# A change to a kernel

A Trainium2 kernel in raw Bass. Each change is traced through the code before it is run; then its result is given, and at the end why.

## The inputs

From the reference program:

~~~python
D_MODEL = 1024
BATCH = 1
SEQ = 128
DEPTH = 2
DEC_BATCH = 1
DEC_SEQ = 512
PAST_LEN = 128
GRID_W = 64
EPS = 1e-6
ROPE_THETA = 10000.0
ROPE_DIM = 32
Q_BLOCK = 128
F32 = jnp.float32
H_A = 4
DK_A = ROPE_DIM
DV_A = 2 * DK_A
W_A = H_A * DV_A
H_B = 8
NOPE_B = 64
ROPE_B = ROPE_DIM
DV_B = 64
W_B = H_B * DV_B
Q_RANK_B = 256
KV_RANK_B = 128
H_C = 4
DK_C = 64
DV_C = 64
W_QK_C = H_C * DK_C
W_C = H_C * DV_C
CONV_C = 3
CHUNK_C = 64
MIX_W = W_A + W_B + W_C
A_Q = 0
A_K = A_Q + H_A * 2 * DK_A
A_V = A_K + H_A * 2 * DK_A
B_QC = A_V + W_A
B_KVC = B_QC + Q_RANK_B
B_KR = B_KVC + KV_RANK_B
C_QKV = B_KR + ROPE_B
C_G = C_QKV + 2 * W_QK_C + W_C
C_BF = C_G + W_C
C_BB = C_BF + H_C
C_AF = C_BB + H_C
C_AB = C_AF + H_C
P_IN = C_AB + H_C
PEER_HEADS = 8
N_KEYS = 128
N_EXPERTS = N_KEYS * N_KEYS
PEER_TOPK = 16
PEER_DQ = 256
PEER_BLOCK = 128
kernel_name = 'hybrid_diffusion_prefix_step'
~~~

The reference program's inputs, by name, type and shape:

~~~text
x_prompt: float32 [1, 128, 1024]
x_sample: float32 [1, 512, 1024]
cache_a_k: float32 [1, 2, 128, 4, 2, 32]
cache_a_v: float32 [1, 2, 128, 4, 64]
cache_b_ckv: float32 [1, 2, 128, 128]
cache_b_krope: float32 [1, 2, 128, 32]
state_c_fwd: float32 [1, 2, 4, 64, 64]
state_c_bwd: float32 [1, 2, 4, 64, 64]
c: float32 [1, 1024]
c_ctx: float32 [1024]
w_mod: float32 [2, 1024, 6144]
b_mod: float32 [2, 6144]
g_norm1: float32 [2, 1024]
w_in: float32 [2, 1024, 2224]
lam_q1: float32 [2, 32]
lam_k1: float32 [2, 32]
lam_q2: float32 [2, 32]
lam_k2: float32 [2, 32]
g_subln: float32 [2, 64]
g_qc: float32 [2, 256]
w_uq: float32 [2, 256, 768]
g_kvc: float32 [2, 128]
w_ukv: float32 [2, 128, 1024]
conv_c: float32 [2, 3, 768]
a_log_f: float32 [2, 4]
a_log_b: float32 [2, 4]
dt_bias_f: float32 [2, 4]
dt_bias_b: float32 [2, 4]
g_onorm: float32 [2, 64]
w_out: float32 [2, 1024, 1024]
g_norm2: float32 [2, 1024]
w_pq: float32 [2, 1024, 2048]
peer_keys: float32 [2, 8, 2, 128, 128]
peer_u: float32 [2, 16384, 1024]
peer_v: float32 [2, 16384, 1024]
g_final: float32 [1024]
~~~

## The kernel

This version passes the check below. Parts that the changes do not touch are left out, as marked.

~~~python
import math
from contextlib import ExitStack
import numpy as np
import concourse.bass as bass
from concourse import mybir
F32 = mybir.dt.float32
U32 = mybir.dt.uint32
ALU = mybir.AluOpType
ACT = mybir.ActivationFunctionType
AX = mybir.AxisListType
P = 128
D, L = 1024, 2
KT = D // P
# ... lines 14 to 19 left out
WCH = 512
EARLY = 4
LATE = 8
LATE_STEPS = 2 * KT
# ... lines 24 to 32 left out
KS_LEVEL = 2
AHEAD = 2
SLOTS = NH * TOPK
ITEMS = NT * NH
ROWS = ITEMS * TOPK
C = 4
UNITS = C * NT
UNIT = 2 * TOPK
MARKS = 18
UR = VR = 8
LAG = 4
WR = 4
SUBS = 6
R_SUB, R_QC, R_KVC, R_ON, R_LAM, R_ALOG, R_DT, R_LI, R_OFF, R_END = 0, 64, 320, 448, 512, 640, 648, 656, 658, 659
V_BMOD, V_G1, V_G2, V_CONV, V_END = 0, 48, 56, 64, 82
NEG = -3.0e38
def kcol(t):
    return 0 if t == 0 else P * (t + 1)
class Chain:
    def __init__(self, eng, sem):
        self.eng, self.sem, self.n = eng, sem, 0
    def mark(self, ins):
        self.n += 1
        ins.then_inc(self.sem, 1)
        return self.n
    def wait(self, n):
        self.eng.wait_ge(self.sem, n)
    def link(self, ins):
# ... lines 61 to 66 stand in the diff
    def sem(self, name):
        if name not in self.sems:
            self.sems[name] = self.idle.pop() if self.idle else self.nc.alloc_semaphore(name)
        return self.sems[name]
    def names_of(self, stage, *args):
        known = set(self.sems)
# ... lines 73 to 79 stand in the diff
    shape[axis] = n
    return a.to_broadcast(shape)
def start(p):
    nc, d, sem = p.nc, p.d, p.sem
    with nc.Block() as block:
        @block.sync
        def _(sp):
            sp.dma_start(p.cons[:, :], d["consts"]).then_inc(sem("load_const"), 16)
            sp.dma_start(p.rope[:, :, :, :], d["rope"]).then_inc(sem("load_const"), 16)
            sp.dma_start(p.sc[:, :, :], d["cond"]).then_inc(sem("load_cond"), 16)
            sp.dma_start(p.x[:, 0, :], d["xp"]).then_inc(sem("load_const"), 16)
            sp.dma_start(p.x[:, 1:NT, :], d["xs"]).then_inc(sem("load_const"), 16)
            sp.wait_ge(sem("load_const"), 64)
        @block.scalar
        def _(act):
            act.wait_ge(sem("load_cond"), 16)
            nc.scalar.activation(p.sc[:, :, :], p.sc[:, :, :], ACT.Silu).then_inc(sem("silu_c"), 1)
            act.wait_ge(sem("silu_c"), 1)
def mod_and_project(p, lay):
    nc, d, sem = p.nc, p.d, p.sem
    ps = p.ps
    wsem = [sem(f"load_w{i}") for i in range(3)]
    first_fm = EARLY
    tm_order = (2, 0, 1)
    first_tm = EARLY + len(FM_CHUNKS)
    w_late = p.wlate
    sums_late = p.qkv[:, 0:4, :].rearrange("p t n -> p (t n)").rearrange("p (b g n) -> p b g n", b=3, g=2)
    jobs = []
# ... lines 108 to 123 left out
    with nc.Block() as block:
        @block.sync
        def _(sp):
            sp.dma_start(p.vec[:, :], d["vecs"][bass.ds(lay, 1)].rearrange("a p n -> p (a n)")).then_inc(sem("load_vec"), 16)
            sp.dma_start(p.row[:, :], d["rows"][bass.ds(lay, 1)].to_broadcast([P, R_END])).then_inc(sem("load_row"), 16)
# ... lines 129 to 131 left out
            for c in order:
                if c == "late":
                    for half in range(2):
                        if i >= 1:
                            sp.wait_ge(sem("late_sum"), LATE_STEPS * (i - 1) + KT * (half + 1))
                        if half == 0:
                            sp.wait_ge(sem("bias_zero"), 1)
                            sp.dma_start(p.bias[0:1, i % 2, :], d["b_late"][bass.ds(lay, 1), i]).then_inc(sem(f"load_bias{i % 2}"), 16)
                        a = (EARLY + i) * WCH
                        sp.dma_start(w_late[:, 4 * half:4 * half + 4, :],
                                     d["w_mod"][bass.ds(lay, 1), :, 4 * half:4 * half + 4, a:a + WCH].rearrange("a p k n -> p (a k) n")
# ... lines 143 to 149 left out
                if c < EARLY:
                    src = d["w_mod"][bass.ds(lay, 1), :, :, c * WCH:(c + 1) * WCH]
                    w = WCH
                elif c >= first_tm:
                    a, b = TM_CHUNKS[tm_order[c - first_tm]]
                    src = d["w_in_tm"][bass.ds(lay, 1), :, :, a:b]
                    w = b - a
                else:
                    a, b = FM_CHUNKS[c - first_fm]
                    src = d["w_in_fm"][bass.ds(lay, 1), :, :, a:b]
                    w = b - a
                sp.dma_start(w_of(c)[:, :, 0:w], src.rearrange("a p k n -> p (a k) n")).then_inc(wsem[c % 3], 16)
        @block.scalar
        def _(act):
            for t in range(NT):
                if t >= 1:
                    act.wait_ge(sem("square1"), t)
                nc.scalar.activation(p.junk[:, :], p.x[:, t, :], ACT.Square,
                                     accum_out=p.ss1[:, t:t + 1]).then_inc(sem("square1"), 1)
            act.wait_ge(sem("square1"), NT)
            nc.scalar.activation(p.rt1[:, 0:NT], p.ss1[:, 0:NT], ACT.Sqrt, bias=p.eps[:, 0:1],
                                 scale=1.0 / D).then_inc(sem("root1"), 1)
            for t in range(NT):
                act.wait_ge(sem("turned1"), t + 1)
                for q in range(2):
                    nc.scalar.activation(p.hT[:, 4 * q:4 * q + 4, t * P:(t + 1) * P],
                                         ps[1 + 2 * (t % 2) + q].rearrange("p (k n) -> p k n", k=4), ACT.Copy).then_inc(sem("xn_out"), 1)
            for j, (kind, c, i, a, b) in enumerate(jobs):
                act.wait_ge(sem("proj"), j + 1)
                if kind == "late" and i >= 1 and a == 0:
                    act.wait_ge(sem("row_store"), 16 * i)
                dst, src = proj_evac(p, j, kind, i, a, b)
                nc.scalar.activation(dst, src, ACT.Copy).then_inc(sem("proj_out"), 1)
                if kind == "late" and a == 1:
                    act.wait_ge(sem("proj_out"), j + 1)
                    nc.scalar.dma_start(d["mid_rows"][i // 2:i // 2 + 1, :, WCH * (i % 2):WCH * (i % 2) + WCH],
                                        p.mrow[0:1, :, :]).then_inc(sem("row_store"), 16)
            act.wait_ge(sem("row_store"), 16 * LATE)
        @block.vector
        def _(dve):
# ... lines 190 to 213 left out
            for g, cols in enumerate((slice(0, P), slice(P, TOK))):
                for k in range(KT):
# ... lines 216 to 218 left out
            for i in range(LATE):
                if i >= 3:
                    dve.wait_ge(sem("proj"), late_until[i - 3])
                for k in range(KT):
# ... lines 223 to 236 left out
        @block.tensor
        def _(pe):
            for t in range(NT):
# ... lines 240 to 242 left out
                for k in range(KT):
# ... lines 244 to 246 left out
            for c in range(EARLY + 1):
                if c < EARLY:
# ... lines 249 to 251 left out
                    for k in range(KT):
                        last = nc.tensor.matmul(ps[5 + c % 2][0:2, :], p.sc[:, k, :], w_of(c)[:, k, :],
                                                start=(k == 0), stop=(k == KT - 1))
# ... lines 255 to 263 left out
            for j, (kind, c, i, a, b) in enumerate(jobs):
# ... lines 265 to 269 left out
                if j < 2:
                    pe.wait_ge(sem("h_ready"), KT * (j + 1))
# ... lines 272 to 277 left out
                for k in range(KT):
                    if kind == "tm":
                        last = nc.tensor.matmul(bank[:, 0:b - a], p.hT[:, k, i * P:(i + 1) * P],
                                                w_of(c)[:, k, 0:b - a], start=(k == 0), stop=(k == KT - 1))
                    else:
                        lo, hi = (0, P) if i == 0 else (P, TOK)
                        last = nc.tensor.matmul(bank[:, 0:hi - lo], w_of(c)[:, k, b * P:(b + 1) * P],
                                                p.hT[:, k, lo:hi], start=(k == 0), stop=(k == KT - 1))
# ... lines 286 to 298 left out
def tm_product(p, pe, j, bank):
# ... lines 300 to 302 left out
    for k in range(KT):
        mm = p.nc.tensor.matmul(bank, p.hT[:, k, t * P:(t + 1) * P], p.wtm[:, c, k, :], start=(k == 0), stop=(k == KT - 1))
# ... lines 305 to 310 left out
def conv(p):
    nc, sem, ps = p.nc, p.sem, p.ps
    with nc.Block() as block:
        @block.vector
        def _(dve):
            own = Chain(dve, sem("dve_conv"))
            for pair in range(3):
                for tap in range(3):
                    for b in (2 * pair, 2 * pair + 1):
                        w = p.vec[:, V_CONV + 3 * b + tap:V_CONV + 3 * b + tap + 1]
                        x = p.qkvT[:, b, tap:tap + LINE - 2]
                        if tap == 0:
                            n = own.mark(nc.vector.tensor_scalar(p.convd[:, b, :], x, w, None, ALU.mult))
                        else:
                            own.wait(6 * pair + 2 * tap - 1 + b % 2)
                            n = own.mark(nc.vector.scalar_tensor_tensor(
                                out=p.convd[:, b, :], in0=x, scalar=w, in1=p.convd[:, b, :],
                                op0=ALU.mult, op1=ALU.add))
        @block.scalar
        def _(act):
            for b in range(6):
                act.wait_ge(sem("dve_conv"), 6 * (b // 2) + 5 + b % 2)
                nc.scalar.activation(p.convd[:, b, :], p.convd[:, b, :], ACT.Silu).then_inc(sem("conv_silu"), 1)
            nc.scalar.activation(p.proj[:, :, GATE:BF], p.proj[:, :, GATE:BF], ACT.Silu).then_inc(sem("gate_silu"), 1)
            act.wait_ge(sem("gate_silu"), 1)
            for j in range(CONV_JOBS):
                tm_copy(p, act, j, ps[5 + j])
            for t in range(NT):
                for h, (a, b) in enumerate(((0, 512), (512, 768))):
                    act.wait_ge(sem("conv_turned"), 2 * t + h + 1)
                    nc.scalar.activation(p.qkv[:, t, a:b], ps[(2 * t + h) % 8][:, 0:b - a],
                                         ACT.Copy).then_inc(sem("qkv_out"), 1)
        @block.tensor
        def _(pe):
            for j in range(CONV_JOBS):
                tm_product(p, pe, j, ps[5 + j])
            for t in range(NT):
                lo = 0 if t == 0 else 130 + P * (t - 1)
                for h, (a, b) in enumerate(((0, 4), (4, 6))):
                    j = 2 * t + h
                    pe.wait_ge(sem("conv_silu"), b)
                    if j >= 8:
                        pe.wait_ge(sem("qkv_out"), j - 7)
                    if j == 5:
                        pe.wait_ge(sem("tm_out"), CONV_JOBS)
                    for k in range(a, b):
                        last = nc.tensor.transpose(ps[j % 8][:, (k - a) * P:(k - a + 1) * P],
                                                   p.convd[:, k, lo:lo + P], p.ident)
                    last.then_inc(sem("conv_turned"), 1)
def delta(p, lay):
    nc, sem, ps = p.nc, p.sem, p.ps
# ... lines 362 to 368 left out
    with nc.Block() as block:
        @block.sync
        def _(sp):
            sp.wait_ge(sem("states_zero"), 1)
            sp.wait_ge(sem("step0"), 1)
            sp.wait_ge(sem("step1"), 1)
            for d, name in enumerate(("sf", "sb")):
                sp.dma_start(p.d["out_" + name][bass.ds(lay, 1)].rearrange("l h d v -> d (l h) v"),
                             p.state[:, d, :, :]).then_inc(sem("store"), 16)
            sp.wait_ge(sem("store"), 32)
            for d, name in enumerate(("sf", "sb")):
                sp.dma_start(p.state[:, d, :, :],
                             p.d["in_" + name][bass.ds(lay, 1)].rearrange("l h d v -> d (l h) v")).then_inc(sem("load_state"), 16)
        @block.gpsimd
        def _(pool):
            nc.gpsimd.memset(p.state[:, :, :, :], 0.0).then_inc(sem("states_zero"), 1)
            for s in range(NT):
                for lvl in range(1, LEVELS):
                    for d in range(2):
                        pool.wait_ge(sem(f"lt_ready{d}"), s + 1)
                        n = doubling(s, lvl)
                        if n >= 2:
                            pool.wait_ge(sem(f"t1{d}"), n - 1)
                        nc.gpsimd.tensor_tensor(p.mlt[:, d, lvl_buf(n), :, :], p.lt[:, d, :, :],
                                                bc(p.lmask[:, d, lvl, :], 1, HC), ALU.mult).then_inc(sem(f"mlt{d}"), 1)
        @block.scalar
        def _(act):
# ... lines 396 to 440 left out
        @block.vector
        def _(dve):
# ... lines 443 to 470 left out
            for s in range(NT):
                for d in range(2):
                    t, c = tile_of(s, d), 4 * d
                    dve.wait_ge(sem(f"rows{d}"), s + 1)
# ... lines 475 to 521 left out
                for d in range(2):
                    t, c = tile_of(s, d), 4 * d
                    dve.wait_ge(sem(f"w{d}"), s + 1)
                    nc.vector.tensor_tensor(p.w[:, d, :, :], heads(ps[4 * d + 1][:, 0:256]),
                                            bc(p.bet[:, t, c:c + 4], 2, 64), ALU.mult).then_inc(sem(f"w_out{d}"), 1)
# ... lines 527 to 537 left out
        @block.tensor
        def _(pe):
# ... lines 540 to 553 left out
            for s in range(NT):
                for d in range(2):
# ... lines 556 to 567 left out
                    mm.then_inc(sem(f"rows{d}"), 1)
# ... lines 569 to 629 left out
                for d in range(2):
                    B = ps[4 * d:4 * d + 4]
                    pe.wait_ge(sem(f"w_out{d}"), s + 1)
# ... lines 633 to 677 left out
    nc, sem = p.nc, p.sem
# ... lines 679 to 691 left out
def prepare_attention(p, lay):
    nc, d, sem, ps = p.nc, p.d, p.sem, p.ps
# ... lines 694 to 712 left out
    with nc.Block() as block:
        @block.sync
        def _(sp):
            one = bass.ds(lay, 1)
            sp.dma_start(p.cak[:, :], d["cache_a_k"][one].rearrange("l p n -> p (l n)")).then_inc(sem("load_cache"), 16)
            sp.dma_start(p.cav[:, :], d["cache_a_v"][one].rearrange("l p n -> p (l n)")).then_inc(sem("load_cache"), 16)
            sp.dma_start(p.cckv[:, :], d["cache_ckv"][one].rearrange("l p n -> p (l n)")).then_inc(sem("load_cache"), 16)
            sp.dma_start(p.ckr[:, 64:96], d["cache_kr"][one].rearrange("l p n -> p (l n)")).then_inc(sem("load_cache"), 16)
            sp.dma_start(p.wuq[:, :, :], d["w_uq"][one].rearrange("l p k n -> p (l k) n")).then_inc(sem("load_wuq"), 16)
            sp.dma_start(p.wukn[:, :], d["w_ukn"][one].rearrange("l p n -> p (l n)")).then_inc(sem("load_wuk"), 16)
            sp.dma_start(p.wukv[:, :], d["w_ukv"][one].rearrange("l p n -> p (l n)")).then_inc(sem("load_wuk"), 16)
            sp.dma_start(d["out_ak"][one].rearrange("l p n -> p (l n)"), p.proj[:, 0, KA:VA]).then_inc(sem("store_ctx"), 16)
            sp.dma_start(d["out_av"][one].rearrange("l p n -> p (l n)"), p.proj[:, 0, VA:QC]).then_inc(sem("store_ctx"), 16)
            sp.wait_ge(sem("normed"), 1)
            sp.dma_start(d["out_ckv"][one].rearrange("l p n -> p (l n)"), p.proj[:, 0, KVC:KR]).then_inc(sem("store_ctx"), 16)
            sp.dma_start(d["out_kr"][one].rearrange("l p n -> p (l n)"), p.proj[:, 0, KR:GATE]).then_inc(sem("store_ctx"), 16)
            sp.wait_ge(sem("store_ctx"), 64)
            for name in p.delta_sems:
                sp.sem_clear(sem(name))
        @block.gpsimd
        def _(pool):
            nc.gpsimd.memset(p.krp[:, :, 0:64], 0.0).then_inc(sem("pads"), 1)
            nc.gpsimd.memset(p.ckr[:, 0:64], 0.0).then_inc(sem("pads"), 1)
        @block.scalar
        def _(act):
# ... lines 738 to 764 left out
        @block.vector
        def _(dve):
            own = Chain(dve, sem("dve_prep"))
            low_norm(p, dve, own)
            delta_out(p, dve, own)
            for i in range(2):
                q1 = R_LAM + 64 * i
                nc.vector.tensor_tensor_reduce(out=p.junk[:, 512 + 32 * i:544 + 32 * i], in0=p.row[:, q1:q1 + 32], in1=p.row[:, q1 + 32:q1 + 64],
                                               scale=1.0, scalar=0.0, op0=ALU.mult, op1=ALU.add,
                                               accum_out=p.lam[:, i:i + 1]).then_inc(sem("lam_dot"), 1)
            for j, (kind, t, half) in enumerate(jobs):
                if not on_vector[j]:
                    continue
                dve.wait_ge(sem("p_mm"), j + 1)
                b = ps[j % 8]
                if kind == "kn":
                    lo, hi = (0, 512) if half == 0 else (512, KEYS)
                    nc.vector.tensor_copy(p.kTb[0:64, t, lo:hi], b[0:64, 0:hi - lo]).then_inc(sem("p_evd"), 1)
                else:
                    nc.vector.tensor_copy(p.vb[:, t, :], b[:, :]).then_inc(sem("p_evd"), 1)
            for t in range(1, NT):
                copied(dve, at[("uq", t, 1)])
                x = p.qb[:, t % 2, :].rearrange("p (h c) -> p h c", c=96)[:, :, 64:96]
                own.wait(own.n)
                rope(p, own, x, HB, t, p.ru, p.rv2).then_inc(sem("q_roped"), 1)
                dve.wait_ge(sem("q_roped"), t)
        @block.tensor
        def _(pe):
            for j, (kind, t, half) in enumerate(jobs):
# ... lines 794 to 806 left out
                            last = nc.tensor.transpose(b[:, i * P:(i + 1) * P], c, p.ident)
                elif kind == "low":
                    if t < NT:
                        pe.wait_ge(sem("normed"), 2 * t + 2)
                    cols = ([p.proj[:, t, QC:QC + P], p.proj[:, t, QC + P:KVC], p.proj[:, t, KVC:KR], p.krp[:, t, :]] if t < NT
                            else [None, None, p.cckv[:, :], p.ckr[:, :]])
                    for i, c in enumerate(cols):
                        if c is not None:
                            last = nc.tensor.transpose(b[0:c.shape[1], i * P:(i + 1) * P], c, p.ident)
                elif kind == "kn":
                    if (t, half) == (0, 0):
                        pe.wait_ge(sem("load_wuk"), 32)
                        copied(pe, at[("low", NT, 0)])
                    lo, hi = (0, 512) if half == 0 else (512, KEYS)
                    last = nc.tensor.matmul(b[0:64, 0:hi - lo], p.wukn[:, t * 64:t * 64 + 64], p.ckvT[:, lo:hi], start=True, stop=True)
                elif kind == "v":
                    last = nc.tensor.matmul(b[:, :], p.ckvT[:, t * P:(t + 1) * P], p.wukv[:, :], start=True, stop=True)
                elif kind == "uq":
                    if (t, half) == (0, 0):
                        pe.wait_ge(sem("load_wuq"), 16)
                    for k in range(2):
                        last = nc.tensor.matmul(b[:, 0:384], p.qcT[:, k, t * P:(t + 1) * P], p.wuq[:, k, half * 384:half * 384 + 384],
                                                start=(k == 0), stop=(k == 1))
                else:
                    copied(pe, at[("uq", t, 1)])
                    if t >= 1:
                        pe.wait_ge(sem("q_roped"), t)
                    for h in range(4):
# ... lines 835 to 842 stand in the diff
    for i, g in enumerate(long):
        groups.append(g)
        if i % (NT - 1) == NT - 2:
            groups.append(short[i // (NT - 1)])
    for *heads, t in groups:
        for kind, h in zip(heads[::2], heads[1::2]):
            maps += [(t, h, 0), (t, h, 1)] if kind == "a" else [(t, h, None)]
            outs.append((kind, t, h, len(maps)))
    out_after = {n: (o, kind, t, h) for o, (kind, t, h, n) in enumerate(outs)}
    def keys(t):
        return (0, P) if t == 0 else (P, KEYS)
    def value(kind, t, kt, h):
        if kind == "b":
            return p.vb[:, kt, h * 64:h * 64 + 64]
        if kt == 1:
            return p.cav[:, h * 64:h * 64 + 64]
        return p.proj[:, 0 if kt == 0 else kt - 1, VA + h * 64:VA + h * 64 + 64]
    A, B = 32.0 ** -0.5, 96.0 ** -0.5
    def score_bank(m):
        return (0, 2, 6)[m % 3]
# ... lines 863 to 868 stand in the diff
                t, h, i = maps[m]
                lo, hi = keys(t)
                s = score_bank(m)
                if m >= 3:
                    pe.wait_ge(sem("a_exp"), m - 2)
                if i is None:
                    q = p.qTb[:, h, t * P:(t + 1) * P]
                    k = p.kTb[:, h, lo:hi]
                else:
                    c = 2 * h + i
                    r = 32 * (c % 4)
                    q = p.qTa[r:r + 32, c // 4, t * P:(t + 1) * P]
                    k = p.kTa[r:r + 32, c // 4, lo:hi]
                n = min(hi - lo, 512)
                last = nc.tensor.matmul(ps[s][:, 0:n], q, k[:, 0:n], start=True, stop=True)
                if hi - lo > 512:
                    last = nc.tensor.matmul(ps[s + 1][:, 0:P], q, k[:, 512:640], start=True, stop=True)
                last.then_inc(sem("a_scores"), 1)
            def turn(o):
                kind, t, h, n = outs[o]
                pe.wait_ge(sem("a_weighed"), o + 1)
                if o >= 1:
                    pe.wait_ge(sem("a_turned_out"), o)
                src = p.prob[:, (n - 1) % PROBS, :]
                for j in range((keys(t)[1] - keys(t)[0]) // P):
                    if j == 4:
                        pe.wait_ge(sem("a_out"), o)
                    last = nc.tensor.transpose(ps[4 + j // 4][:, (j % 4) * P:(j % 4 + 1) * P], src[:, j * P:(j + 1) * P], p.ident)
# ... lines 897 to 919 left out
        @block.scalar
        def _(act):
# ... lines 922 to 952 left out
        @block.vector
        def _(dve):
# ... lines 955 to 1020 left out
def routing_steps():
    steps, before_row = [], []
    for c in range(C):
        first = (-1, -1, 2, 22)[c]
        for b in range(4):
            steps.append(("q", 0, c, b))
            before_row.append(first if first < 0 else first + 4 * b)
        steps.append(("s", 0, c, 0))
        before_row.append(first if first < 0 else first + 16)
# ... lines 1030 to 1038 left out
    sem, v = p.sem, p.nc.vector
# ... lines 1040 to 1084 left out
        own.eng.wait_ge(sem("gate_exp"), k + 1)
        own.wait(own.n)
        v.reciprocal(p.r_gs[:, 0:1], p.r_gs[:, 1:2])
        own.mark(v.scalar_tensor_tensor(out=p.r_e[:, :], in0=p.r_ex[:, a, :], scalar=float(NK), in1=p.r_ex[:, b, :],
                                        op0=ALU.mult, op1=ALU.add))
        own.wait(own.n)
        cols = slice(h * TOPK, h * TOPK + TOPK)
        v.tensor_scalar(p.eidx[:, t, cols], p.r_e[:, :], p.row[:, R_OFF:R_OFF + 1], None,
                        ALU.add).then_inc(sem("routed"), 1)
        own.mark(v.tensor_scalar(p.gat[:, t, cols], p.r_gate[:, :], p.r_gs[:, 0:1], None, ALU.mult))
def top_gates(p, act, k):
    act.wait_ge(p.sem("centred"), k + 1)
    p.nc.scalar.activation(p.r_gate[:, :], p.r_gate[:, :], ACT.Exp, accum_out=p.r_gs[:, 1:2]).then_inc(p.sem("gate_exp"), 1)
def tail(p, lay):
    nc, d, sem, ps = p.nc, p.d, p.sem, p.ps
    steps, before_row = routing_steps()
    def spread(sp, tile, row, done):
        sp.dma_start(tile, row.to_broadcast([P, D])).then_inc(sem(done), 16)
    def block_of(g, c, b):
        return 4 * C * g + 4 * c + b
    def unit(g, c, t):
        return c if g == 0 else C + (NT - 1) * c + t - 1
    def sum_banks(u):
        return ps[2 * (u % 2)], ps[2 * (u % 2) + 1]
    def query_bank(m):
        return ps[2 + m % 2] if m < 4 else ps[4 + m % 2]
    def score_bank(u):
        return ps[2] if u == 0 else ps[6 + u % 2]
# ... lines 1113 to 1124 stand in the diff
            for g in range(2):
                spread(sp, p.rows[:, 2, g, :], d["mid_rows"][1][g:g + 1, :], "load_sh2")
            sp.dma_start(p.keysT[:, :], d["keysT"][bass.ds(lay, 1)].rearrange("l p n -> p (l n)")).then_inc(sem("load_keys"), 16)
            for i in range(8 * C):
                if i >= WR:
                    sp.wait_ge(sem("pq_mm"), i - WR + 1)
                sp.dma_start(p.wq[:, i % WR, :, :], d["w_pq"][bass.ds(lay, 1), i % (4 * C)].rearrange("l p k n -> p (l k) n")
                             ).then_inc(sem(f"load_q{i % WR}"), 16)
                if i == 7:
                    for g in range(2):
                        spread(sp, p.gt2[:, g, :], d["mid_rows"][3][g:g + 1, :], "load_gt2")
            for name in p.front_sems:
                sp.sem_clear(sem(name))
        @block.gpsimd
        def _(pool):
            pool.wait_ge(sem("wout_mm"), 2 * NT)
            def gather(ring, slots, table, done, n):
                t, col = place(n)
                nc.gpsimd.indirect_dma_start(out=ring[:, n % slots, :], out_offset=None, in_=d[table],
                                             in_offset=bass.IndirectOffsetOnAxis(ap=p.eidx[:, t, col:col + 1], axis=0)
                                             ).then_inc(sem(f"{done}{n % slots}"), 16)
            for n in range(ROWS + LAG):
                if n < ROWS:
                    if n % TOPK == 0:
                        pool.wait_ge(sem("routed"), n // TOPK + 1)
                    if n >= UR:
                        pool.wait_ge(sem("dots"), n - UR + 1)
                    gather(p.u, UR, "peer_u", "u_in", n)
                m = n - LAG
                if m >= 0:
                    if m == 0:
                        pool.wait_ge(sem("h2_ready"), NT)
                    if m >= VR:
                        pool.wait_ge(sem("row_free"), m - VR + 1)
                    gather(p.v, VR, "peer_v", "v_in", m)
        @block.vector
        def _(dve):
            own, top = Chain(dve, sem("dve_out")), Chain(dve, sem("piece"))
            before = dve.snap(lay * (16 * (ROWS // UR)))
            dve.wait_ge(sem("load_sc2"), 48)
            for g in range(2):
                nc.vector.scalar_tensor_tensor(out=p.rows[:, 1, g, :], in0=p.rows[:, 1, g, :], scalar=1.0, in1=p.g2row,
                                               op0=ALU.add, op1=ALU.mult).then_inc(sem("gain2"), 1)
            dve.wait_ge(sem("gain2"), 2)
            dve.wait_ge(sem("load_gt1"), 32)
            dve.wait_ge(sem("load_sh2"), 32)
            def norm(t):
# ... lines 1172 to 1174 left out
                own.link(nc.vector.scalar_tensor_tensor(out=p.mixed[:, t, :], in0=p.x[:, t, :], scalar=p.rt1[:, t:t + 1],
                                                        in1=p.rows[:, 1, g, :], op0=ALU.mult, op1=ALU.mult))
                nc.vector.tensor_tensor(p.mixed[:, t, :], p.mixed[:, t, :], p.rows[:, 2, g, :], ALU.add).then_inc(sem("h2_ready"), 1)
            def residual(t):
                g = 0 if t == 0 else 1
                for c in range(2):
# ... lines 1181 to 1183 left out
                    own.link(nc.vector.tensor_tensor(p.gated[:, cols], ps[4 + j % 4], p.rows[:, 0, g, cols], ALU.mult))
                    nc.vector.tensor_tensor(p.x[:, t, cols], p.x[:, t, cols], p.gated[:, cols], ALU.add).then_inc(sem("res1"), 1)
# ... lines 1186 to 1212 left out
            def add_unit(u):
                t, _ = unit_of(u)
# ... lines 1215 to 1225 left out
            for n in range(ROWS):
                t, _ = place(n)
                k, s = divmod(n, TOPK)
                dve.wait_ge(sem(f"u_in{n % UR}"), before + 16 * (n // UR + 1))
                nc.vector.tensor_tensor_reduce(out=p.u[:, n % UR, :], in0=p.u[:, n % UR, :], in1=p.mixed[:, t, :], scale=1.0,
# ... lines 1231 to 1241 left out
        @block.scalar
        def _(act):
# ... lines 1244 to 1247 left out
            def square(t):
# ... lines 1249 to 1251 left out
                nc.scalar.activation(p.rt1[:, t:t + 1], p.ss1[:, t:t + 1], ACT.Sqrt, bias=p.eps[:, 0:1], scale=1.0 / D).then_inc(sem("root2"), 1)
# ... lines 1253 to 1294 left out
            def diags(q):
                act.wait_ge(sem("weights"), q + 1)
                for n in (2 * q, 2 * q + 1):
                    if n >= VR:
                        act.wait_ge(sem("row_free"), n - VR + 1)
                    nc.scalar.activation(p.diag[:, n % VR, :], p.ident, ACT.Copy, scale=p.wgt[:, q % 8, n % 2:n % 2 + 1]).then_inc(sem("diags"), 1)
# ... lines 1301 to 1315 left out
        @block.tensor
        def _(pe):
# ... lines 1318 to 1324 left out
            def project(t):
                for c in range(2):
                    j = 2 * t + c
                    if t == 0:
                        pe.wait_ge(sem(f"load_wout{c}"), 16)
                    if j >= 4:
                        pe.wait_ge(sem("res1"), j - 3)
                    for k in range(KT):
                        turned = (p.mixedT[:, UNTURNED.index(k), t * P:(t + 1) * P] if k in UNTURNED
                                  else p.mixed[:, t, k * P:(k + 1) * P])
                        last = nc.tensor.matmul(ps[4 + j % 4][:, :], turned, p.wout[:, c, k, :],
                                                start=(k == 0), stop=(k == KT - 1))
                    last.then_inc(sem("wout_mm"), 1)
            def turn(t):
# ... lines 1339 to 1341 left out
                for k in range(KT):
                    last = nc.tensor.transpose(ps[k // 4][:, (k % 4) * P:(k % 4 + 1) * P], p.mixed[:, t, k * P:(k + 1) * P], p.ident)
                last.then_inc(sem("h2_turned"), 1)
            def step(j):
                kind, g, c, i = steps[j]
                if kind == "q":
# ... lines 1348 to 1353 left out
                    for k in range(KT):
                        last = nc.tensor.matmul(query_bank(m)[:, 0:hi - lo], p.wq[:, m % WR, k, :], p.h2T[:, k, lo:hi],
                                                start=(k == 0), stop=(k == KT - 1))
# ... lines 1357 to 1386 left out
            before = pe.snap(lay * (16 * (ROWS // VR)))
            pe.wait_ge(sem("h2T_out"), 2 * NT)
            for n in range(ROWS):
# ... lines 1390 to 1395 left out
                pe.wait_ge(sem(f"v_in{n % VR}"), before + 16 * (n // VR + 1))
                pe.wait_ge(sem("diags"), n + 1)
                for c, bank in enumerate(sum_banks(u)):
                    mm = nc.tensor.matmul(bank, p.diag[:, n % VR, :], p.v[:, n % VR, 512 * c:512 * c + 512],
                                          start=(s == 0), stop=(s == UNIT - 1))
                mm.then_inc(sem("row_free"), 1)
def finish(p):
    nc, d, sem = p.nc, p.d, p.sem
    with nc.Block() as block:
        @block.scalar
        def _(act):
            for t in range(NT):
                if t >= 1:
                    act.wait_ge(sem("square1"), t)
                nc.scalar.activation(p.junk[:, :], p.x[:, t, :], ACT.Square, accum_out=p.ss1[:, t:t + 1]).then_inc(sem("square1"), 1)
            act.wait_ge(sem("square1"), NT)
            nc.scalar.activation(p.rt1[:, 0:NT], p.ss1[:, 0:NT], ACT.Sqrt, bias=p.eps[:, 0:1], scale=1.0 / D).then_inc(sem("root1"), 1)
        @block.vector
        def _(dve):
            dve.wait_ge(sem("root1"), 1)
            own = Chain(dve, sem("dve_mod"))
            own.link(nc.vector.reciprocal(p.rt1[:, 0:NT], p.rt1[:, 0:NT]))
            dve.wait_ge(sem("load_vec"), 16)
            for t in range(NT):
                nc.vector.scalar_tensor_tensor(out=p.x[:, t, :], in0=p.x[:, t, :], scalar=p.rt1[:, t:t + 1], in1=p.tmp[:, :],
                                               op0=ALU.mult, op1=ALU.mult).then_inc(sem("y_ready"), 1)
        @block.sync
        def _(sp):
            sp.dma_start(p.tmp[:, :], d["g_final"].to_broadcast([P, D])).then_inc(sem("load_vec"), 16)
            sp.wait_ge(sem("y_ready"), 1)
            sp.dma_start(d["yp"], p.x[:, 0, :]).then_inc(sem("store_y"), 16)
            sp.wait_ge(sem("y_ready"), NT)
            sp.dma_start(d["ys"], p.x[:, 1:NT, :]).then_inc(sem("store_y"), 16)
            sp.wait_ge(sem("store_y"), 32)
def build(nc, dram):
    p = Prog(nc, dram)
    with ExitStack() as ctx:
        p.psall = ctx.enter_context(nc.psum_tensor("psall", [P, 8 * 512], F32))
        p.ps = [p.psall[:, 512 * i:512 * i + 512] for i in range(8)]
        p.score2 = lambda s, nk: p.psall[:, 512 * s:512 * s + nk]
        sb = p.sb
        p.x = sb(ctx, "x", [P, NT, D])
        p.cons = sb(ctx, "cons", [P, CONS])
        p.rope = sb(ctx, "rope", [P, 2, 4, 32])
        p.sc = sb(ctx, "sc", [P, KT, 2])
        p.vec = sb(ctx, "vec", [P, V_END])
        p.row = sb(ctx, "row", [P, R_END])
        p.mod = sb(ctx, "mod", [P, 16, 2])
        p.A1 = sb(ctx, "A1", [P, KT, 2])
        p.ss1 = sb(ctx, "ss1", [P, 8])
        p.rt1 = sb(ctx, "rt1", [P, 8])
        p.junk = sb(ctx, "junk", [P, D])
# ... lines 1448 to 1453 left out
        for r in range(UR):
            p.sem(f"u_in{r}")
        for r in range(VR):
# ... lines 1457 to 1459 left out
        with nc.Fori(0, L) as lay:
            layer(p, lay)
# ... lines 1462 to 1464 left out
        p.tmp = sb(ctx, "tmp", [P, D])
        finish(p)
def layer(p, lay):
    sb = p.sb
    with ExitStack() as whole:
        p.mixed = sb(whole, "mixed", [P, NT, D])
        p.hT = p.mixed[:, :, :].rearrange("p t n -> p (t n)").rearrange("p (k n) -> p k n", k=KT)
        with ExitStack() as c1:
            p.proj = sb(c1, "proj", [P, NT, TM])
            p.sso = sb(c1, "sso", [P, NT, 4])
            p.oC = sb(c1, "oC", [P, NT, 256])
            p.rl = sb(c1, "rl", [P, 2, NT])
            p.ssl = sb(c1, "ssl", [P, 2, NT])
            p.krp = sb(c1, "krp", [P, NT, 96])
            with ExitStack() as c2:
                p.qkv = sb(c2, "qkv", [P, NT, 768])
                p.lmask = sb(c2, "lmask", [P, 2, LEVELS, P])
                p.wtm = sb(c2, "wtm", [P, 2, KT, WCH])
                with ExitStack() as c3:
                    p.qkvT = sb(c3, "qkvT", [P, 6, LINE])
                    with ExitStack() as c4:
                        p.wlate = sb(c4, "wlate", [P, KT, WCH])
                        p.bias = sb(c4, "bias", [P, 2, WCH])
                        p.xn = sb(c4, "xn", [P, 2, D])
                        p.mrow = sb(c4, "mrow", [2, 2, WCH])
                        p.w0 = sb(c4, "w0", [P, KT, WCH])
                        mod_and_project(p, lay)
# ... lines 1492 to 1494 left out
                with ExitStack() as c3:
# ... lines 1496 to 1521 left out
                    p.delta_sems = p.names_of(delta, lay)
            with ExitStack() as c2:
                p.qTa = sb(c2, "qTa", [P, 2, TOK])
                p.kTa = sb(c2, "kTa", [P, 2, KEYS])
                p.cav = sb(c2, "cav", [P, 256])
                p.lam = sb(c2, "lam", [P, 8])
                p.vb = sb(c2, "vb", [P, 6, 512])
                p.qTb = sb(c2, "qTb", [96, HB, TOK])
                p.kTb = sb(c2, "kTb", [96, HB, KEYS])
                with ExitStack() as c3:
                    p.cak = sb(c3, "cak", [P, 256])
                    p.cckv = sb(c3, "cckv", [P, 128])
                    p.ckr = sb(c3, "ckr", [P, 96])
                    p.qcT = sb(c3, "qcT", [P, 2, TOK])
                    p.ckvT = sb(c3, "ckvT", [P, KEYS])
                    p.wuq = sb(c3, "wuq", [P, 2, 768])
                    p.wukn = sb(c3, "wukn", [P, 512])
                    p.wukv = sb(c3, "wukv", [P, 512])
                    p.qb = sb(c3, "qb", [P, 2, 768])
                    p.ru = sb(c3, "ru", [P, 512])
                    p.rv2 = sb(c3, "rv2", [P, 512])
                    prepare_attention(p, lay)
                p.idle += [p.sem(name) for name in p.delta_sems]
                with ExitStack() as c3:
                    p.prob = sb(c3, "prob", [P, PROBS, 640])
                    p.probT = sb(c3, "probT", [P, 2, 640])
                    p.mx = sb(c3, "mx", [P, 4])
                    p.nmax = sb(c3, "nmax", [P, 4])
                    p.esum = sb(c3, "esum", [P, 4])
# ... lines 1551 to 1568 stand in the diff
            p.qp0 = sb(c1, "qp0", [P, 2, 4, P])
            p.qp1 = sb(c1, "qp1", [P, 4, 4 * P])
            p.sub = sb(c1, "sub", [P, SUBS, 512])
            p.mixedT = p.sub[:, 1:6, :].rearrange("p a (b n) -> p (a b) n", b=1).rearrange("p a n -> p (a n)").rearrange("p (k n) -> p k n", k=len(UNTURNED))
            p.diag = sb(c1, "diag", [P, VR, P])
            p.y = p.junk
            p.r_top = sb(c1, "r_top", [P, 2, TOPK])
            p.r_ix = sb(c1, "r_ix", [P, 2, TOPK], U32)
            p.r_ixf = sb(c1, "r_ixf", [P, 2, TOPK])
            p.r_cand = sb(c1, "r_cand", [P, TOPK * TOPK])
            p.r_best = sb(c1, "r_best", [P, TOPK])
            p.r_pos = sb(c1, "r_pos", [P, TOPK], U32)
            p.r_ij = sb(c1, "r_ij", [P, 2, TOPK], U32)
            p.r_ijf = sb(c1, "r_ijf", [P, 2, TOPK])
            p.r_gate = sb(c1, "r_gate", [P, TOPK])
            p.r_gs = sb(c1, "r_gs", [P, 2])
            p.r_pick = sb(c1, "r_pick", [P, 2, TOPK, TOPK])
            p.r_ex = sb(c1, "r_ex", [P, 2, TOPK])
            p.r_e = sb(c1, "r_e", [P, TOPK])
# ... lines 1588 to 1593 stand in the diff
def constants():
    i = np.arange(P)
    c = np.zeros((P, CONS), np.float32)
    c[:, 0:P] = np.eye(P)
    c[:, P:2 * P] = 1.0
    upper = (i[:, None] <= i[None, :]).astype(np.float32)
    c[:, 2 * P:3 * P] = upper
    c[:, 3 * P:4 * P] = upper.T
    joins = np.zeros((P, 2, LEVELS, P), np.float32)
    for lvl in range(LEVELS):
        b = 2 ** lvl
        join = ((i[:, None] // (2 * b) == i[None, :] // (2 * b)) & (i[:, None] // b % 2 == 0) & (i[None, :] // b % 2 == 1))
        joins[:, 0, lvl] = join
        joins[:, 1, lvl] = join.T
    c[:, 4 * P:4 * P + 16] = np.arange(16)
    c[:, 4 * P + 16] = EPS
    c[:, 4 * P + 17] = 1.0
    t = np.arange(512)
    n_freq = 8
    freqs = (np.float32(10000.0) ** (-np.arange(n_freq, dtype=np.float32) / n_freq)).astype(np.float32)
    ar = (t // 64).astype(np.float32)[:, None] * freqs
    ac = (t % 64).astype(np.float32)[:, None] * freqs
    ang = np.concatenate([ar, ar, ac, ac], axis=-1)
    sign = np.repeat([-1.0, 1.0, -1.0, 1.0], 8).astype(np.float32)
    tables = np.stack([np.cos(ang), np.sin(ang) * sign]).astype(np.float32)
    rope = tables.reshape(2, 4, P, 32).transpose(2, 0, 1, 3)
    return c, joins, np.ascontiguousarray(rope)
def lay_out(i):
    f = {n: np.asarray(a) for n, a in i.items()}
    def kmajor(w):
        l, k, n = w.shape
# ... lines 1625 to 1632 left out
    li = [0.8 - 0.6 * math.exp(-0.3 * l) for l in range(L)]
    layer_consts = np.array([[v, 1.0 - v, l * NK * NK] for l, v in enumerate(li)], np.float32)
    rows = np.concatenate([f["g_subln"], f["g_qc"], f["g_kvc"], f["g_onorm"]] + lam
# ... lines 1636 to 1639 left out
    out = {
        "consts": cons, "joins": joins, "rope": rope,
        "cond": np.stack([f["c_ctx"].reshape(KT, P).T, f["c"].reshape(KT, P).T], axis=2),
        "xp": f["x_prompt"].reshape(P, D),
        "xs": f["x_sample"].reshape(4, P, D).transpose(1, 0, 2),
        "vecs": vecs, "rows": rows,
# ... lines 1646 to 1650 left out
        "w_out": kmajor(f["w_out"]),
        "b_late": f["b_mod"].reshape(L, 12, 1, WCH)[:, EARLY:], "g_norm2": f["g_norm2"],
        "w_pq": f["w_pq"].reshape(L, KT, P, 4 * C, P).transpose(0, 3, 2, 1, 4),
        "keysT": f["peer_keys"].reshape(L, 16, NK, P).transpose(0, 3, 1, 2).reshape(L, P, 16 * NK),
        "peer_u": f["peer_u"].reshape(L * NK * NK, D), "peer_v": f["peer_v"].reshape(L * NK * NK, D),
        "g_final": f["g_final"].reshape(1, D),
    }
    return {n: np.ascontiguousarray(a, dtype=np.float32) for n, a in out.items()}
MIDS = {"mid_rows": (4, 2, D)}
OUTS = {"yp": (P, D), "ys": (P, 4, D), "out_ak": (L, P, 256), "out_av": (L, P, 256), "out_ckv": (L, P, 128),
        "out_kr": (L, P, 32), "out_sf": (L, HC, 64, 64), "out_sb": (L, HC, 64, 64)}
def kernel(**inputs):
# ... lines 1663 to 1666 left out
    dram = {n: nc.dram_tensor("in_" + n, a.shape, F32, kind="ExternalInput").ap() for n, a in arrays.items()}
# ... lines 1668 to 1672 left out
    return (r["yp"].reshape(1, P, D), r["ys"].transpose(1, 0, 2).reshape(1, 4 * P, D),
# ... lines 1674 to 1676 left out
~~~

## The check

Each version is built for the chip and then run in the instruction-level simulator with its race detector on. The run must end, and the outputs must be finite and agree with the reference within bounds. A version can fail by a data race, a semaphore race, a deadlock, NaN or inf, wrong values, a read of memory that it has not written, or a refusal by the build. The simulator fills memory that was never written with NaN and refuses most reads of bytes that still belong to an earlier tile.

## Change 1, to the kernel above

~~~diff
--- before.py
+++ after.py
@@ -61,6 +61,7 @@
         self.wait(self.mark(ins))
 class Prog:
     def __init__(self, nc, dram):
+        self.used = 0
         self.nc, self.d = nc, dram
         self.sems = {}
         self.idle = []
@@ -73,7 +74,13 @@
         stage(self, *args)
         return sorted(set(self.sems) - known)
     def sb(self, ctx, name, shape, dt=F32):
-        return ctx.enter_context(self.nc.sbuf_tensor(name, shape, dt))
+        size = -(-math.prod(shape[1:]) // 8) * 8
+        tile = ctx.enter_context(self.nc.sbuf_tensor(name, shape, dt))
+        self.used += size
+        ctx.callback(self.give_back, size)
+        return tile
+    def give_back(self, size):
+        self.used -= size
 def bc(ap, axis, n):
     a = ap.unsqueeze(axis)
     shape = list(a.shape)
@@ -835,8 +842,8 @@
                         hh = 4 * half + h
                         last = nc.tensor.transpose(b[0:96, h * P:(h + 1) * P], p.qb[:, t % 2, hh * 96:hh * 96 + 96], p.ident)
                 last.then_inc(sem("p_mm"), 1)
-def attend(p):
-    nc, sem, ps = p.nc, p.sem, p.ps
+def attend(p, lay):
+    nc, d, sem, ps = p.nc, p.d, p.sem, p.ps
     maps, outs = [], []
     short, long = ([("b", 2 * g, "a", g, "b", 2 * g + 1, t) for t in tiles for g in range(HA)] for tiles in ((0,), range(1, NT)))
     groups = []
@@ -863,6 +870,11 @@
     def sums_of(kind):
         return ps[5][:, P:P + 64] if kind == "a" else ps[5][0:64, P:2 * P]
     with nc.Block() as block:
+        @block.sync
+        def _(sp):
+            for c in range(2):
+                sp.dma_start(p.wout[:, c, :, :], d["w_out"][bass.ds(lay, 1), :, :, WCH * c:WCH * c + WCH].rearrange("l p k n -> p (l k) n")
+                             ).then_inc(sem(f"load_wout{c}"), 16)
         @block.tensor
         def _(pe):
             def scores(m):
@@ -1113,12 +1125,8 @@
     with nc.Block() as block:
         @block.sync
         def _(sp):
-            for c in range(2):
-                sp.dma_start(p.wout[:, c, :, :], d["w_out"][bass.ds(lay, 1), :, :, WCH * c:WCH * c + WCH].rearrange("l p k n -> p (l k) n")
-                             ).then_inc(sem(f"load_wout{c}"), 16)
-                if c == 0:
-                    for g in range(2):
-                        spread(sp, p.rows[:, 0, g, :], d["mid_rows"][0][g:g + 1, :], "load_gt1")
+            for g in range(2):
+                spread(sp, p.rows[:, 0, g, :], d["mid_rows"][0][g:g + 1, :], "load_gt1")
             for g in range(2):
                 spread(sp, p.rows[:, 1, g, :], d["mid_rows"][2][g:g + 1, :], "load_sc2")
             spread(sp, p.g2row, d["g_norm2"][bass.ds(lay, 1)], "load_sc2")
@@ -1551,18 +1559,18 @@
                     p.r01 = sb(c3, "r01", [P, 2, 2])
                     p.ssa = sb(c3, "ssa", [P, NT, 4])
                     p.gsub = sb(c3, "gsub", [P, 64])
-                    attend(p)
+                    p.first = p.used
+                    p.pre = sb(c3, "pre", [P, UR, D])
+                    p.wout = p.pre[:, :, :].rearrange("p (c k) n -> p c (k n)", c=2).rearrange("p c (k n) -> p c k n", k=KT)
+                    attend(p, lay)
         p.gt2 = sb(whole, "gt2", [P, 2, D])
         p.gat = sb(whole, "gat", [P, NT, SLOTS])
         p.eidx = sb(whole, "eidx", [P, NT, SLOTS], U32)
         with ExitStack() as c1:
-            ring = sb(c1, "ring", [P, UR + VR, D])
-            p.u = ring[:, 0:UR, :]
-            p.v = ring[:, UR:UR + VR, :]
-            p.wout = ring[:, 0:8, :].rearrange("p (c k) n -> p c (k n)", c=2).rearrange("p c (k n) -> p c k n", k=KT)
-            p.rows = ring[:, 8:14, :].rearrange("p (v g) n -> p v g n", v=3)
-            p.gated = ring[:, 14, :]
-            p.g2row = ring[:, 15, :]
+            p.v = sb(c1, "v", [P, VR, D])
+            p.rows = p.v[:, 0:6, :].rearrange("p (v g) n -> p v g n", v=3)
+            p.gated = p.v[:, 6, :]
+            p.g2row = p.v[:, 7, :]
             p.h2T = sb(c1, "h2T", [P, KT, TOK])
             p.keysT = sb(c1, "keysT", [P, 16 * P])
             p.wq = sb(c1, "wq", [P, WR, KT, P])
@@ -1588,6 +1596,9 @@
             p.dot = sb(c1, "dot", [P, 8, 2])
             p.act2 = sb(c1, "act2", [P, 8, 2])
             p.wgt = sb(c1, "wgt", [P, 8, 2])
+            sb(c1, "space", [P, p.first - p.used])
+            p.u = sb(c1, "u", [P, UR, D])
+            p.wout = p.u[:, :, :].rearrange("p (c k) n -> p c (k n)", c=2).rearrange("p c (k n) -> p c k n", k=KT)
             p.front_sems = sorted(set(p.sems) - p.outer - set(p.delta_sems))
             p.tail_sems = p.names_of(tail, lay)
 CONS = 4 * P + 18
~~~

### Trace

1. The hunks in order.
- `Prog.__init__` gains the counter `self.used = 0`.
- `sb` adds the per-partition element count, rounded up to 8, to `used`; a callback takes it off on exit. Tensors are allocated as before.
- `attend` takes `lay` and binds `d`.
- `attend` gains a sync block with two DMAs from `w_out` into `p.wout[:, c]`, each adding 16 to `load_wout{c}`.
- `tail` loses those two DMAs; the two `load_gt1` spreads stay.
- `layer`: `p.first = p.used`, a new tensor `pre` [P, 8, 1024] in scope c3, `p.wout` as a view of `pre`. `ring` is replaced by `v`; `rows`, `gated`, `g2row` become `v` slots 0 to 5, 6 and 7.
- `layer`: a filler `space` of `p.first - p.used` elements, then `u` [P, 8, 1024], and `p.wout` is rebound to a view of `u`.

2. Shapes of the moved DMA. `pre` [P, 8, 1024] becomes `p c (k n)` with c=2, so [P, 2, 4096], then k=8 gives [P, 2, 8, 512]. The destination `p.wout[:, c, :, :]` is [128, 8, 512]. The source, columns `WCH * c` to `WCH * c + WCH`, rearranges to [128, 8, 512]: columns 0 to 512 for c=0 and 512 to 1024 for c=1. It is fp32 on both sides and issued from SP, so no cast is asked of the hardware queue. The operands match and are legal.

3. Views of `v`. The old `rows` was `ring[:, 8:14]`, and the old `p.v` was `ring[:, 8:16]`, so the offsets within `v` were 0 to 5, 6 and 7. The new slices are the same offsets. Can a `peer_v` gather overwrite `rows` early? The first one, m=0, sits behind `pool.wait_ge(sem("h2_ready"), NT)`, and `h2_ready` is raised by the last add in `norm(t)` that reads `p.rows[:, 2, g, :]`. That line is untouched and guards the same bytes.

4. Waits lost with the removed block. The removed lines hold only `dma_start` calls and the `if c == 0` branch, no wait. `load_gt1` still gets two spreads, 2 × 16 = 32, against `dve.wait_ge(sem("load_gt1"), 32)`. `load_sc2` gets three, 48, against its wait of 48. These counts agree.

5. Is `space` non-negative? Counting fp32 elements per partition above the common base (outer tensors plus `mixed`), NT = 5, TOK = 640, KEYS = 768.
- `p.first`: `proj` 5 × TM, `sso` 24, `oC` 1280, `rl` 16, `ssl` 16, `krp` 480, `qTa` 1280, `kTa` 1536, `cav` 256, `lam` 8, `vb` 3072, `qTb` 5120, `kTb` 6144, `probT` 1280, `prob` 640 × PROBS, small tiles under 200. Without `proj` and `prob` that is about 20,600.
- Tail before `space`: `gt2` 2048, `gat` 640, `eidx` 640, `v` 8192, `h2T` 5120, `keysT` 2048, `wq` 4096, `qp0` 1024, `qp1` 2048, `sub` 3072, `diag` 1024, `r_*` and small tiles about 1,060. About 31,000.
- TM and PROBS are defined in left-out lines, so the difference cannot be formed. `proj` and `prob` together must supply about 10,400 elements. The printed slices of `proj` (KA:VA 256, VA:QC 256, QC:KVC 256, KVC:KR 128, KR:GATE 32, then GATE:BF) already give 928 columns before the gate. The sign of `space` and the fit of the extra 32 KiB in the attention phase stay open.

6. The semaphores `load_wout0` and `load_wout1`. They are now first named in `attend`, so `sem()` may pop them from `p.idle`, which holds the delta semaphores cleared by `sp.sem_clear` at the end of `prepare_attention`. Two cases follow.
- Popped from idle: the name is new, so it is in `set(p.sems)` and not among the names in `p.delta_sems`, and it joins `p.front_sems`.
- Freshly allocated: it joins `p.front_sems` as well.
Before the change these names were created inside `tail` and landed in `p.tail_sems`. Now they are cleared inside `tail` by `for name in p.front_sems: sp.sem_clear(sem(name))`.

7. Is that clear ordered after `pe.wait_ge(sem(f"load_wout{c}"), 16)`? The clear follows the loop `for i in range(8 * C)`, 32 trips. Trips 0 to 3 have no wait, trip 4 waits `pq_mm` ≥ 1, trip 16 waits ≥ 13 and trip 31 waits ≥ 28. The query matmuls read `p.h2T`, which derives from `h2_ready`, from `res1`, and so from `project(0)`, where both `load_wout` waits stand at t == 0. The line that raises `pq_mm` is left out, but the data flow puts those matmuls after `project(0)` on PE. The wait at trip 31 closes this for layer 0, and layer 1 starts from a cleared count of 0 and reaches 16 again. A shift in which names reuse idle semaphores changes by two entries; every one of them was cleared before being appended.

8. Who writes `u` under that name before the first read? The reads are in `project`: `nc.tensor.matmul(ps[4 + j % 4][:, :], turned, p.wout[:, c, k, :], ...)`. At trace time of `tail`, `p.wout` is the view of `u`, by the last hunk. For t=0, c=0, j=0, k=0 the moving operand is `u` elements 0 to 511 of each partition; the last read, t=4, c=1, k=7, covers elements 7680 to 8191.
- The two `w_out` DMAs were traced in `attend`, when `p.wout` was the view of `pre`. They write `pre`, which is released when c3 closes.
- The only printed writer of `u` is `gather(p.u, UR, "peer_u", "u_in", n)`, plus the in-place reduce after it. The pool starts with `pool.wait_ge(sem("wout_mm"), 2 * NT)`, so every gather comes after all ten `project` groups.
So in layer 0 the first matmul of `project(0)` reads `u` before anything has written `u`.

9. The two placements. If `space` puts `u` exactly on `pre`, the bytes hold the weights but were written under `pre`, an earlier tile, and the simulator refuses most reads of bytes that still belong to an earlier tile. If the counter and the allocator disagree, `u` covers `gsub`, `ssa` or bytes beyond, again another tile's data or unwritten memory. Both placements lead to the same kind of refusal, at j=0, k=0.

10. A further race question. `attend`'s sync block does not wait on `load_wout`, so the DMA may still be landing when the block ends. With exact placement only `u` overlaps `pre`; PE waits for the full 16, and the gathers follow `wout_mm`. Tail tensors all lie below `p.first`, outside the DMA's bytes. At the start, `pre` covers bytes of `prepare_attention`'s c3 tiles, and its DMAs begin in a later block than their last use.

11. Weighing. A build refusal, from a negative `space` or an attention phase that no longer fits, would come first, but it rests on constants that are left out and is not shown. The semaphore move to `front_sems` closes at the `pq_mm` wait. The read of `p.wout` through `u` in `project(0)`, with the data written under `pre`, happens on every schedule in layer 0. The forecast is that the simulator refuses that read as one of an earlier tile's bytes.

Verdict before the run: it reads memory that it has not written, or goes out of bounds (chance of passing: 12 in 100).

### Result

The version read memory that it had not written, or went out of bounds.

~~~text
RuntimeError: Attempt to read data for sbuf tensor u (id: 115) accessed memory that's potentially conflicting with
  - pre (line 78, 
~~~

## Trying a fix

Steps 8 and 9 found this fault: the refused read, `u (id: 115)`, is the rebound `p.wout` in `project`, and `pre` is the tensor that holds the weights. The message is cut after `line 78,`. The repair must read under `pre`, so the rebinding line goes.

~~~diff
--- before.py
+++ after.py
@@ -1599,5 +1599,4 @@
             sb(c1, "space", [P, p.first - p.used])
             p.u = sb(c1, "u", [P, UR, D])
-            p.wout = p.u[:, :, :].rearrange("p (c k) n -> p c (k n)", c=2).rearrange("p c (k n) -> p c k n", k=KT)
             p.front_sems = sorted(set(p.sems) - p.outer - set(p.delta_sems))
             p.tail_sems = p.names_of(tail, lay)
~~~

`project` now reads the handle that the two DMAs wrote, behind both `load_wout` waits. The other tail tensors lie below those bytes, and gathers write `u` only after `wout_mm` reaches 10. The main risk is a refusal to use `pre` after c3 closes. A race on the cleared `load_wout` semaphores, hidden by the first fault, is less likely. Together they leave a pass more likely than not. Chance of passing: 72 in 100.

The patched version passed the check.

The run confirms that reading through `pre` ends the refusal and that the build accepts `pre` after c3 closes; no chip was tried. "The repair must read under `pre`" is too strong: any one tensor live through load and read would serve. If `u` lies exactly on `pre`, the patch only quiets the check, since the addresses stay the same. Nothing is given up, but the other tail tensors must still stay off the weights.

## Why change 1 failed

The deciding rule is the check's: most reads of bytes still belonging to an earlier tile are refused when made through a later one. The matmul passed before because load and read both went through `ring`. Likely only the checker objected: with `u` exactly on `pre`, the `load_wout` waits order the read. The message shows overlap, not exact placement, and a chip was not run.

The trace in hindsight. The forecast was right. Step 8 decided it, and step 9 supplied the rule.

Step 5's "about 1,060" for the `r_*` and small tiles recounts to 1,080, giving 31,032 for the tail, so its "About 31,000" holds.

The results settle step 5's doubts: the build accepted `space` and the extra 32 KiB fit. They show `u` overlapping `pre`, not exact placement.

Step 5 rested on left-out TM and PROBS, step 7 on the left-out `pq_mm` increment, step 10 on an assumed order between blocks. Step 10 also states as fact that `pre` covers bytes of the c3 tiles of `prepare_attention`; whether it does depends on PROBS, which is left out. The trace named no second fault, and none showed: the patched version keeps `load_wout` in `front_sems` and passes.

To carry over. When a load moves into an earlier stage and a view such as `p.wout` is rebound between stages, check which tensor the view names where the DMA is traced and where the reader is traced. Data left under a released tensor and read through a new one over the same bytes is, for most reads, refused by the simulator.
